# A change to a kernel

A Trainium2 kernel in raw Bass. Each change is traced through the code before it is run; then its result is given, and at the end why.

## The inputs

From the reference program:

~~~python
D_MODEL = 1024
BATCH = 1
SEQ = 1024
DEPTH = 1
CHUNK = 64
EPS = 1e-6
A_WIDTH = 512
CONV_WIDTH_A = 3
N_HEADS = 8
N_KV_HEADS = 2
HEAD_DIM = 64
WINDOW = 128
WINDOW_CHUNKS = WINDOW // CHUNK
SGU_LEN = 128
SGU_GROUPS = 4
SGU_WIDTH = 512
SGU_GROUP_DIM = SGU_WIDTH // SGU_GROUPS
N_BRANCH = 3
BRANCH_WIDTH = 512
D_FF = 2816
CONV_WIDTH_F = 3
SPLIT_SIZES = (A_WIDTH, A_WIDTH, A_WIDTH,
               N_HEADS * HEAD_DIM, N_KV_HEADS * HEAD_DIM, N_KV_HEADS * HEAD_DIM,
               SGU_WIDTH, SGU_WIDTH,
               N_BRANCH * D_MODEL)
D_IN = sum(SPLIT_SIZES)
SPLIT_POINTS = [int(c) for c in np.cumsum(SPLIT_SIZES)[:-1]]
kernel_name = 'hybrid_gated_conv_swa_sgu_convffn'
_drawn_inputs = setup_inputs
def setup_inputs(seed: int = 0) -> dict:
    key = jax.random.key(seed)
    ks = jax.random.split(key, 17)
    f32 = jnp.float32
    nrm = lambda k, shape, scale: jax.random.normal(k, shape, f32) * scale
    return {
        'x': nrm(ks[0], (BATCH, SEQ, D_MODEL), 1.0),
        'mix_norm_g': 1.0 + nrm(ks[1], (DEPTH, D_MODEL), 0.02),
        'w_in': nrm(ks[2], (DEPTH, D_MODEL, D_IN), D_MODEL ** -0.5),
        'b_in': nrm(ks[3], (DEPTH, D_IN), 0.02),
        'conv_a_w': nrm(ks[4], (DEPTH, CONV_WIDTH_A, A_WIDTH), CONV_WIDTH_A ** -0.5),
        'q_norm_g': 1.0 + nrm(ks[5], (DEPTH, HEAD_DIM), 0.02),
        'k_norm_g': 1.0 + nrm(ks[6], (DEPTH, HEAD_DIM), 0.02),
        'attn_sink': nrm(ks[7], (DEPTH, N_HEADS), 0.5),
        'sgu_norm_g': 1.0 + nrm(ks[8], (DEPTH, SGU_WIDTH), 0.02),
        'sgu_w': nrm(ks[9], (DEPTH, SGU_GROUPS, SGU_LEN, SGU_LEN), SGU_LEN ** -0.5),
        'sgu_b': 1.0 + nrm(ks[10], (DEPTH, SGU_GROUPS, SGU_LEN), 0.02),
        'w_branch': nrm(ks[11], (DEPTH, N_BRANCH, BRANCH_WIDTH, D_MODEL), BRANCH_WIDTH ** -0.5),
        'w_out': nrm(ks[12], (DEPTH, D_MODEL, D_MODEL), D_MODEL ** -0.5),
        'ffn_norm_g': 1.0 + nrm(ks[13], (DEPTH, D_MODEL), 0.02),
        'w_up': nrm(ks[14], (DEPTH, D_MODEL, 2 * D_FF), D_MODEL ** -0.5),
        'conv_f_w': nrm(ks[15], (DEPTH, CONV_WIDTH_F, 2 * D_FF), CONV_WIDTH_F ** -0.5),
        'w_down': nrm(ks[16], (DEPTH, D_FF, D_MODEL), D_FF ** -0.5),
    }
def setup_inputs(seed=0):
    import zlib
    import numpy as np
    out = dict(_drawn_inputs(seed))
    spreads = {}
    factors = {'q_norm_g': 8.0,
     'k_norm_g': 8.0,
     'attn_sink': 8.0,
     'sgu_norm_g': 8.0,
     'sgu_b': 8.0,
     'ffn_norm_g': 4.257}
    for name, (base, spread) in spreads.items():
        noise = np.random.default_rng([zlib.crc32(name.encode()), seed]).standard_normal(out[name].shape)
        drawn = base * np.exp(spread * noise) if base else spread * noise
        out[name] = __import__('jax').numpy.asarray(drawn.astype(out[name].dtype))
    for name, factor in factors.items():
        out[name] = (out[name] * factor).astype(out[name].dtype)
    return out
~~~

## The kernel

This version passes the check below. Parts that the changes do not touch are left out, as marked.

~~~python
from contextlib import ExitStack
import concourse.bass as bass
from concourse import mybir
F32 = mybir.dt.float32
F32R = mybir.dt.float32r
ALU = mybir.AluOpType
ACT = mybir.ActivationFunctionType
AX_X = mybir.AxisListType.X
P = 128
S = 1024
D = 1024
KD = D // P
NT = S // P
HALF = 512
BR = 512
KB = BR // P
HD = 64
CHUNK = 64
# ... lines 19 to 21 left out
EPS = 1e-6
SBUF_BYTES = 212800
B_SV, B_K, B_V, B_Q, B_U = 0, 4, 5, 6, 10
B_GC, B_A, B_GA, B_GB, B_OUT, B_FF = 14, 30, 42, 58, 74, 82
C_SV, C_K, C_V, C_Q, C_U, C_GC, C_A, C_GA, C_GB = 0, 4, 5, 6, 10, 14, 22, 34, 42
Z_K, Z_V, Z_Q, Z_U, Z_GC, Z_A, Z_GA, Z_GB, Z_FF = 0, 1, 2, 6, 10, 26, 38, 54, 70
class Count:
    def __init__(self):
        self.n, self.shift = 0, 0
    def up(self):
        self.n += 1
        return self.n + self.shift
# ... lines 34 to 38 left out
def hybrid_layer(nc, x, w_in, bias, w_branch, w_out, w_up, w_down, mix_g, ffn_g, sv_bias, sgu_wt,
                 sgu_b, sgu_g, conv_a, conv_f, q_gain, k_gain, sink, alibi, ident, head_ones, out):
    with ExitStack() as ctx:
        base = nc.sbuf_base
        ctx.enter_context(nc.sbuf_tensor("arena", [P, SBUF_BYTES // 4], F32))
        def at(name, offset, shape, dt=F32):
            size = 4
            for n in shape[1:]:
                size *= n
            assert offset + size <= SBUF_BYTES - 32, (name, offset + size)
            start = (base + 31) // 32 * 32
            return nc.alloc_sbuf_tensor_at(name, shape, dt, offset=start + offset)
        K1 = 1024
        R1, MG, YB, QR = 0, 64 * K1, 96 * K1, 128 * K1
        RING = QR + 46336
        TMP = RING + 24 * K1
        CST = TMP + 8 * K1
        h_hi = at("h_hi", R1, [P, KD, S], F32R)
        h_lo = at("h_lo", R1 + 32 * K1, [P, KD, S], F32R)
        merged = at("merged", MG, [P, KD, S])
        x1 = at("x1", MG, [P, NT, D])
        vhat = at("vhat", MG, [P, NT, BR])
# ... lines 61 to 68 stand in the diff
        wide_y_lo = at("wide_y_lo", YB + 16 * K1, [P, KD, HALF], F32R)
        q = at("q", QR, [P, 4, S])
        v_win = at("v_win", QR + 16384, [P, 16, P])
        k_pad = at("k_pad", QR + 24576, [P, CHUNK + S])
        alibi_sb = at("alibi_sb", QR + 28928, [P, 2, HALF])
        q_st = at("q_st", QR + 33024, [P, 2, 2, 4, CHUNK])
        v_st = at("v_st", QR + 37120, [P, 2, P])
        probs = at("probs", QR + 38144, [P, 2 * HALF])
# ... lines 77 to 83 stand in the diff
        a_conv = at("a_conv", QR + 20480, [P, S])
        a_ch = at("a_ch", QR + 24576, [P, 2 + S])
        a_y = at("a_y", QR + 28928, [P, S])
        wide_q_hi = at("wide_q_hi", QR, [P, KD, HALF], F32R)
        wide_q_lo = at("wide_q_lo", QR + 16384, [P, KD, HALF], F32R)
        x_norm = at("x_norm", QR + 33024, [P, 2, D])
        ffn_g_sb = at("ffn_g_sb", QR + 41216, [P, D])
        wd_hi = at("wd_hi", QR, [P, 2, D], F32R)
        wd_lo = at("wd_lo", QR + 8192, [P, 2, D], F32R)
        up_g = at("up_g", QR + 16384, [P, 2 + S])
        up_v = at("up_v", QR + 20512, [P, 2 + S])
        conv_g = at("conv_g", QR + 24640, [P, S])
        conv_v = at("conv_v", QR + 28736, [P, S])
        raw = at("raw", RING, [P, 2, D])
        ring_hi = at("ring_hi", RING + 8 * K1, [P, 2, D], F32R)
# ... lines 99 to 102 left out
        def small(name, shape):
            t = at(name, place[0], shape)
            n = 4
            for m in shape[1:]:
                n *= m
            place[0] += (n + 31) // 32 * 32
            return t
        ident_sb = small("ident_sb", [P, P])
        ones_sb = small("ones_sb", [P, P])
        bias_sb = small("bias_sb", [P, 50])
        conv_f_sb = small("conv_f_sb", [P, 2 * FF_TILES * 3])
        conv_a_sb = small("conv_a_sb", [P, KB * 3])
        q_gain_sb = small("q_gain_sb", [P, 1])
        q_scale_sb = small("q_scale_sb", [P, 1])
        k_gain_sb = small("k_gain_sb", [P, 1])
        sgu_g_sb = small("sgu_g_sb", [P, SG])
        sink_sb = small("sink_sb", [P, 8])
# ... lines 120 to 126 stand in the diff
        psum = ctx.enter_context(nc.psum_tensor("psum", [P, 8, HALF], F32))
        def pair(n):
            return psum[:, 2 * n:2 * n + 2, :].rearrange("p a b -> p (a b)")
        def sem(name):
# ... lines 131 to 136 stand in the diff
        ffn_g_in = sem("ffn_g_in")
        out_done = sem("out_done")
        w_hi = sem("w_hi")
        w_lo = sem("w_lo")
        z_done = sem("z_done")
        act_z = sem("act_z")
        dve_z = sem("dve_z")
        pair2_read = sem("pair2_read")
        pair3_read = sem("pair3_read")
        squared = sem("squared")
        rs_ready = sem("rs_ready")
        pool_step = sem("pool_step")
        zeroed = sem("zeroed")
        x_norm_ready = sem("x_norm_ready")
        turned = sem("turned")
        turned_hi = sem("turned_hi")
        turned_lo = sem("turned_lo")
        sv_done = sem("sv_done")
        sv_biased = sem("sv_biased")
        sv_gelu = sem("sv_gelu")
# ... lines 157 to 164 stand in the diff
        mixed = sem("mixed")
        y_ready = sem("y_ready")
        y_hi_done = sem("y_hi_done")
        y_lo_done = sem("y_lo_done")
        staged = sem("staged")
        v_staged = sem("v_staged")
# ... lines 171 to 186 left out
        masked = sem("masked")
        merge_add = sem("merge_add")
        dve_step = sem("dve_step")
        block = ctx.enter_context(nc.Block())
        @block.sync
        def _(sp):
            def load(const, per, i, src, width=D):
                slot = const % 2
                if const >= 2:
                    sp.wait_ge(w_lo, const - 1 + per * i)
                sp.dma_start(raw[:, slot, 0:width], src).then_inc(raw_in[slot], 16)
# ... lines 198 to 209 stand in the diff
                full = dst[:, :, :].rearrange("p a b -> p (a b)") if dst is sgu_wt_sb else dst[:, :]
# ... lines 211 to 220 stand in the diff
            for c in range(4, 6):
                load(c, 0, 0, w_in[c])
            sp.wait_ge(sv_biased, NT)
            sp.dma_start(row_sb[:, :], sgu_b.to_broadcast([P, BR])).then_inc(row_in, 16)
            for c in range(6, 10):
                load(c, 0, 0, w_in[c])
            sp.wait_ge(pair3_read, 2)
            sp.dma_start(alibi_sb[:, :, :].rearrange("p a b -> p (a b)"), alibi).then_inc(alibi_in, 16)
            for c in range(10, 14):
                load(c, 0, 0, w_in[c])
            def gate_loads(b0, c0, n):
                with sp.Fori(0, KD) as i:
                    load(b0, 2, i, w_in[c0 + i])
                    load(b0 + 1, 2, i, w_branch[n * KD + i], KB * P)
# ... lines 235 to 242 left out
            sp.wait_ge(m_lo, NT)
            for n in range(4):
                sp.dma_start(x1[:, 2 * n:2 * n + 2, :], x[2 * n * P:(2 * n + 2) * P, :].rearrange("(t p) d -> p t d", p=P)).then_inc(xt_in[n], 16)
            sp.dma_start(ffn_g_sb[:, :], ffn_g.to_broadcast([P, D])).then_inc(ffn_g_in, 16)
            with sp.Fori(0, FF_STEPS) as i:
                load(B_FF, 6, i, w_up[4 * i])
                load(B_FF + 1, 6, i, w_up[4 * i + 1])
                load(B_FF + 2, 6, i, w_up[4 * i + 2])
                load(B_FF + 3, 6, i, w_down[2 * i])
                load(B_FF + 4, 6, i, w_down[2 * i + 1])
                load(B_FF + 5, 6, i, w_up[4 * i + 3])
            for t in range(NT):
                sp.wait_ge(x1_add, 2 * NT + NT * (FF_STEPS - 1) + t + 1)
                sp.dma_start(out[t * P:(t + 1) * P, :], x1[:, t, :]).then_inc(out_done, 16)
            sp.wait_ge(out_done, 16 * NT)
        @block.gpsimd
        def _(pool):
# ... lines 260 to 274 stand in the diff
                for lag, col, width in ((0, 0, D), (2, NT, BR)):
                    t = step - lag
# ... lines 277 to 290 stand in the diff
                    pool.tensor_copy(q_st[rows, g, :, :, :], q[rows, :, bass.ds(i * P, P)].rearrange("p j (c t) -> p c j t", t=CHUNK)).then_inc(staged, 1)
                    pool.wait_ge(staged, 2 * i + g + 1)
            def stage_v(i):
                pool.tensor_copy(v_st[:, :, :], v_win[:, bass.ds(2 * i, 2), :]).then_inc(v_staged, 1)
            stage(0)
            stage_v(0)
# ... lines 297 to 309 left out
        def _(act):
            def hi(const, per, i, dst, tiles=KD):
                slot = const % 2
                act.wait_ge(raw_in[slot], 16 * (const // 2 + 1) + 8 * per * i)
                src = raw[:, slot, 0:tiles * P]
                if len(dst.shape) == 3:
                    src = src.rearrange("p (k n) -> p k n", n=dst.shape[2])
                act.activation(dst, src, ACT.Copy).then_inc(w_hi, 1)
# ... lines 318 to 321 left out
            def rows_squared(src, col):
                act.activation(gate[:, 0:src.shape[1]], src, ACT.Square,
                               accum_out=sumsq[:, col:col + 1]).then_inc(squared, 1)
            n_squared = 0
            for step in range(NT + 2):
                if step < NT:
                    act.wait_ge(xt_in[step % 4], 16 * (step // 4 + 1))
                    if n_squared:
# ... lines 330 to 345 stand in the diff
                    act.activation(vhat[:, t, :], vhat[:, t, :], ACT.Gelu_apprx_tanh).then_inc(sv_gelu, 1)
                    act.wait_ge(sv_gelu, t + 1)
                    act.wait_ge(squared, n_squared)
                    rows_squared(vhat[:, t, :], NT + t)
                    n_squared += 1
            def evac(z, dst, func=ACT.Identity, col=0):
                act.wait_ge(z_done, z + 1)
                return act.activation(dst, pair(z % 2), func, bias=bias_sb[:, col:col + 1])
            def qk_square(n):
# ... lines 355 to 366 stand in the diff
            act.wait_ge(act_z, 1)
            qk_square(0)
            evac(Z_V, v_pad[:, CHUNK:], col=C_V).then_inc(act_z, 1)
            ring_hi_of(B_Q + 1, 0, 0, Z_Q + 1, 0)
            for n in range(4):
                evac(Z_Q + n, q[:, n, :], col=C_Q + n).then_inc(act_z, 1)
# ... lines 373 to 379 stand in the diff
                if n == SG - 1:
                    ring_hi_of(B_GC, 0, 0, Z_GC, 0)
# ... lines 382 to 389 stand in the diff
                def step(i, last):
                    ring_hi_of(b0 + 1, 2, i, z0 + 1, 2, KB)
                    if attention:
                        act.wait_ge(shifted, 2 * i + 2)
                        act.activation(probs[:, :], probs[:, :], ACT.Exp).then_inc(exps, 1)
                        act.activation(sink_e[:, :], sink_e[:, :], ACT.Exp).then_inc(exps, 1)
                    act.wait_ge(z_done, z0 + 1 + 2 * i)
                    act.wait_ge(dve_z, dve0 + i)
                    act.activation(gate[:, :], pair(0), ACT.Sigmoid, bias=bias_sb[:, bass.ds(c0 + i, 1)]).then_inc(act_z, 1)
                    if attention:
                        act.wait_ge(probs_turned, i + 1)
                        act.activation(probs_t[:, :, :].rearrange("p a b -> p (a b)"), pair(3), ACT.Copy).then_inc(probs_t_ready, 1)
# ... lines 402 to 409 left out
            act.wait_ge(pair3_read, 2 + SG + NT)
            for j in range(KB):
# ... lines 412 to 414 left out
                act.wait_ge(dve_z, 15 + 2 * j)
                act.activation(a_c[:, :], pair(z % 2), ACT.Identity, bias=bias_sb[:, C_A + 3 * j:C_A + 3 * j + 1]).then_inc(act_z, 1)
                ring_hi_of(b + 2, 0, 0, z + 2, 0)
                ring_hi_of(b + 3, 0, 0, z + 3, 0)
                act.wait_ge(dve_z, 18 + 2 * j)
                act.activation(y_hi[:, j, :], a_y[:, :], ACT.Copy).then_inc(y_hi_done, 1)
            gates(B_GA, Z_GA, C_GA, 24, lambda: ring_hi_of(B_GB, 0, 0, Z_GB, 0))
            act.wait_ge(z_done, Z_GB)
            for n in range(KB):
                act.activation(y_hi[:, n, :], q[:, n, :], ACT.Copy).then_inc(y_hi_done, 1)
# ... lines 425 to 430 left out
            for t in range(NT):
                act.activation(h_hi[:, :, t * P:(t + 1) * P], merged[:, :, t * P:(t + 1) * P], ACT.Copy).then_inc(m_hi, 1)
# ... lines 433 to 435 left out
            for t in range(NT):
# ... lines 437 to 441 left out
                if t:
                    act.wait_ge(turned, NT + t)
                    act.activation(h_hi[:, :, (t - 1) * P:t * P],
                                   pair(2 + (t - 1) % 2).rearrange("p (k n) -> p k n", n=P), ACT.Copy).then_inc(turned_hi, 1)
            act.wait_ge(turned, 2 * NT)
            act.activation(h_hi[:, :, (NT - 1) * P:], pair(3).rearrange("p (k n) -> p k n", n=P), ACT.Copy).then_inc(turned_hi, 1)
            act.wait_ge(zeroed, 5)
            def up_evac(z, i, dst):
                act.wait_ge(z_done, z + 1 + 4 * i)
                act.activation(dst[:, 2:], pair(z % 2), ACT.Copy).then_inc(act_z, 1)
# ... lines 452 to 454 left out
            def last_val(i):
# ... lines 456 to 458 left out
                act.activation(y_hi[:, 1, :], conv_v[:, :], ACT.Copy).then_inc(y_hi_done, 1)
            def ffn(i, first):
# ... lines 461 to 479 left out
                act.activation(y_hi[:, 0, :], conv_v[:, :], ACT.Copy).then_inc(y_hi_done, 1)
# ... lines 481 to 488 left out
        def _(dve):
            n = Count()
            def lo(const, per, i, dst, part, tiles=KD):
                slot = const % 2
                src = raw[:, slot, 0:tiles * P]
                if len(dst.shape) == 3:
                    src = src.rearrange("p (k n) -> p k n", n=dst.shape[2])
                dve.wait_ge(w_hi, const + 1 + per * i)
                dve.tensor_tensor(dst, src, part.bitcast(F32), ALU.subtract).then_inc(w_lo, 1)
# ... lines 498 to 509 stand in the diff
                    if 0 <= step - lag < NT:
                        seen += 1
                        where[step - lag] = seen
            for step in range(NT + 3):
                if step < NT:
                    t = step
# ... lines 516 to 535 stand in the diff
                if 0 <= t < NT:
# ... lines 537 to 576 stand in the diff
                dve.wait_ge(y_lo_done, k)
            dve.wait_ge(row_in, 32)
            for g in range(SG):
# ... lines 580 to 585 stand in the diff
                dve.wait_ge(mixed, g + 1)
                dve.scalar_tensor_tensor(
                    out=prod[:, :].rearrange("p (a b) -> p a b", b=P), in0=pair(3).rearrange("p (a b) -> p a b", b=P),
                    scalar=sgu_g_sb[:, g:g + 1], in1=row_sb[:, g * P:(g + 1) * P].unsqueeze(1).to_broadcast([P, NT, P]),
                    op0=ALU.mult, op1=ALU.add).then_inc(pair3_read, 1)
                dve.wait_ge(pair3_read, 3 + g)
                dve.wait_ge(act_z, 7 + g)
                dve.tensor_tensor(prod[:, :], prod[:, :], gate[:, :], ALU.mult).then_inc(y_ready, 1)
                split_y(g, prod[:, :], g + 1)
            def merge(i, z0, act0, into):
# ... lines 596 to 598 left out
                if not into:
                    dve.tensor_tensor(row, pair(1), gate[:, :], ALU.mult).then_inc(dve_z, 1)
                    return
                dve.tensor_tensor(prod[:, :], pair(1), gate[:, :], ALU.mult).then_inc(dve_z, 1)
                dve.wait_ge(dve_z, into + i)
                dve.tensor_tensor(row, row, prod[:, :], ALU.add).then_inc(merge_add, 1)
                dve.wait_ge(merge_add, into - 24 + i)
            def softmax_shift(i):
                tiles = probs[:, :].rearrange("p (a b) -> p a b", b=P)
                dve.wait_ge(scores, i + 1)
                dve.tensor_tensor(probs[:, :], pair(2), alibi_sb[:, :, :].rearrange("p a b -> p (a b)"), ALU.add).then_inc(pair2_read, 1)
                dve.wait_ge(pair2_read, 6 + i)
                dve.tensor_reduce(peak[:, :], tiles, AX_X, ALU.max).then_inc(dve_step, 1)
                dve.wait_ge(dve_step, n.up())
                dve.tensor_tensor(peak[:, :], peak[:, :], sink_sb[:, :], ALU.max).then_inc(dve_step, 1)
                dve.wait_ge(dve_step, n.up())
                dve.tensor_tensor(tiles, tiles, peak[:, :].unsqueeze(2).to_broadcast([P, 8, P]), ALU.subtract).then_inc(shifted, 1)
                dve.tensor_tensor(sink_e[:, :], sink_sb[:, :], peak[:, :], ALU.subtract).then_inc(shifted, 1)
                dve.tensor_copy(alibi_sb[:, 0, :], alibi_sb[:, 1, :]).then_inc(dve_step, 1)
                dve.wait_ge(dve_step, n.up())
            def softmax_scale(i):
                tiles = probs[:, :].rearrange("p (a b) -> p a b", b=P)
                dve.wait_ge(exps, 2 * i + 2)
                dve.tensor_reduce(denom[:, :], tiles, AX_X, ALU.add).then_inc(dve_step, 1)
                dve.wait_ge(dve_step, n.up())
                dve.tensor_tensor(denom[:, :], denom[:, :], sink_e[:, :], ALU.add).then_inc(dve_step, 1)
                dve.wait_ge(dve_step, n.up())
                dve.reciprocal(denom[:, :], denom[:, :]).then_inc(dve_step, 1)
                dve.wait_ge(dve_step, n.up())
                dve.tensor_tensor(tiles, tiles, denom[:, :].unsqueeze(2).to_broadcast([P, 8, P]), ALU.mult).then_inc(probs_ready, 1)
            def attention_out(i):
                dve.wait_ge(attended, i + 1)
                for g in range(2):
                    rows = slice(g * HD, (g + 1) * HD)
                    for c in range(2):
                        o = dve.tensor_copy(q[rows, :, bass.ds(i * P + c * CHUNK, CHUNK)],
                                            psum[rows, 6 + c, g * 256:(g + 1) * 256].rearrange("p (j t) -> p j t", t=CHUNK))
                        o.then_inc(pair3_read if g + c == 2 else dve_step, 1)
                for _ in range(3):
                    n.up()
            def gates(b0, z0, act0, into, after, attention=False):
                def step(i, last):
# ... lines 641 to 661 left out
            def taps(dst, src, w, done, between=None):
                dve.tensor_scalar(dst, src[:, 2:], w(2), None, ALU.mult).then_inc(dve_step, 1)
                dve.wait_ge(dve_step, n.up())
                dve.scalar_tensor_tensor(out=dst, in0=src[:, 1:1 + S], scalar=w(1), in1=dst,
                                         op0=ALU.mult, op1=ALU.add).then_inc(dve_step, 1)
                if between:
                    between()
                dve.wait_ge(dve_step, n.up())
                dve.scalar_tensor_tensor(out=dst, in0=src[:, 0:S], scalar=w(0), in1=dst,
                                         op0=ALU.mult, op1=ALU.add).then_inc(done, 1)
            for j in range(KB):
                z, b, col = Z_A + 3 * j, B_A + 3 * j, C_A + 3 * j
# ... lines 674 to 677 left out
                dve.scalar_tensor_tensor(out=a_ch[:, 2:], in0=pair((z + 1) % 2), scalar=bias_sb[:, col + 1:col + 2],
                                         in1=a_c[:, :], op0=ALU.add, op1=ALU.mult).then_inc(dve_z, 1)
                dve.wait_ge(dve_z, 17 + 2 * j)
                taps(a_conv[:, :], a_ch, lambda tap: conv_a_sb[:, 3 * j + tap:3 * j + tap + 1], dve_step)
                dve.wait_ge(dve_step, n.up())
                ring_lo_of(b + 3, 0, 0, z + 3)
                dve.wait_ge(z_done, z + 3)
                dve.scalar_tensor_tensor(out=a_y[:, :], in0=pair(z % 2), scalar=bias_sb[:, col + 2:col + 3],
                                         in1=a_conv[:, :], op0=ALU.add, op1=ALU.mult).then_inc(dve_z, 1)
# ... lines 687 to 692 left out
            def out_lo(first, wide_hi, wide_lo):
                for c in range(4):
                    cols = slice(c * P, (c + 1) * P)
                    lo(first + c, 0, 0, wide_lo[:, :, cols], wide_hi[:, :, cols])
            gates(B_GB, Z_GB, 30, 33, lambda: out_lo(B_OUT, wide_q_hi, wide_q_lo))
            for t in range(NT):
                cols = slice(t * P, (t + 1) * P)
                dve.wait_ge(m_hi, t + 1)
                dve.tensor_tensor(h_lo[:, :, cols], merged[:, :, cols], h_hi[:, :, cols].bitcast(F32), ALU.subtract).then_inc(m_lo, 1)
            out_lo(B_OUT + 4, wide_y_hi, wide_y_lo)
            for half in range(2):
                for t in range(NT):
                    if half == 0 and t % 2 == 0:
                        dve.wait_ge(xt_in[t // 2], 48)
                    dve.wait_ge(o_done, half * NT + t + 1)
                    bank = t % 8 if half == 0 else t % 4
                    dst = x1[:, t, half * HALF:(half + 1) * HALF]
                    dve.tensor_tensor(dst, dst, psum[:, bank, :], ALU.add).then_inc(x1_add, 1)
# ... lines 711 to 714 left out
                    if t >= 2:
                        dve.wait_ge(turned, NT + t - 1)
                    dve.wait_ge(rs_ready, 2 * NT + t + 1)
                    dve.scalar_tensor_tensor(out=x_norm[:, t % 2, :], in0=x1[:, t, :], scalar=rs[:, 2 * NT + t:2 * NT + t + 1],
                                             in1=ffn_g_sb[:, :], op0=ALU.mult, op1=ALU.mult).then_inc(x_norm_ready, 1)
                    if t in (2, 3):
                        ring_lo_of(B_FF + t - 2, 0, 0, Z_FF + t - 2)
                    for r in ([t - 1] if t else []) + ([t] if t == NT - 1 else []):
                        dve.wait_ge(turned_hi, NT + r + 1)
                        cols = slice(r * P, (r + 1) * P)
                        dve.tensor_tensor(h_lo[:, :, cols], pair(2 + r % 2).rearrange("p (k n) -> p k n", n=P),
                                          h_hi[:, :, cols].bitcast(F32), ALU.subtract).then_inc(turned_lo, 1)
            def up_taps(dst, src, c, i, between=None):
                taps(dst[:, :], src, lambda tap: conv_f_sb[:, bass.ds(3 * c + tap + 12 * i, 1)], conv_done, between)
            def inner(r, i):
                dve.wait_ge(silu_done, 2 * i + r + 1)
                dve.tensor_tensor(conv_v[:, :], conv_v[:, :], conv_g[:, :], ALU.mult).then_inc(act_made, 1)
                dve.wait_ge(act_made, 2 * i + r + 1)
                dve.wait_ge(y_hi_done, 3 * KB + 2 * i + r + 1)
                dve.tensor_tensor(y_lo[:, r, :], conv_v[:, :], y_hi[:, r, :].bitcast(F32), ALU.subtract).then_inc(y_lo_done, 1)
# ... lines 735 to 740 left out
            def add_down(i, tiles=range(NT)):
                for t in tiles:
                    dve.wait_ge(d_done, NT * i + t - NT + 1)
                    dve.tensor_tensor(x1[:, t, :], x1[:, t, :], pair(2 + t % 2), ALU.add).then_inc(x1_add, 1)
# ... lines 745 to 773 left out
        def _(pe):
            def product(z, r_hi, r_lo, tiles, halves=(0, 1)):
                s = z % 2
                for k in range(tiles):
                    w = slice(k * P, (k + 1) * P)
                    for part, (weights, moving) in enumerate(((ring_hi, r_hi), (ring_hi, r_lo), (ring_lo, r_hi))):
                        for half in halves:
                            mm = pe.matmul(psum[:, 2 * s + half, :], weights[:, s, w],
                                           moving[:, k, half * HALF:(half + 1) * HALF],
                                           start=(k == 0 and part == 0), stop=(k == tiles - 1 and part == 2))
                return mm
            def rows_product(bank, t, a_hi, a_lo, wide_hi, wide_lo, tiles=KD):
                rows = slice(t * P, (t + 1) * P)
                for k in range(tiles):
                    for part, (a, w) in enumerate(((a_hi, wide_hi), (a_hi, wide_lo), (a_lo, wide_hi))):
                        mm = pe.matmul(psum[:, bank, :], a[:, k, rows], w[:, k, :],
                                       start=(k == 0 and part == 0), stop=(k == tiles - 1 and part == 2))
                return mm
            def turn_rows(dst, src):
# ... lines 793 to 799 stand in the diff
                    if step >= 2:
                        pe.wait_ge(dve_z, step - 1)
                    turn_rows(pair(step % 2), x_in[:, step % 4, :])
                t = step - 1
                if t >= 0:
                    if t == 0:
                        pe.wait_ge(w_lo, 4)
                    pe.wait_ge(dve_z, t + 1)
                    if t >= 2:
                        pe.wait_ge(sv_biased, t - 1)
                    rows_product(4 + t % 2, t, h_hi, h_lo, wide_y_hi, wide_y_lo).then_inc(sv_done, 1)
            def ring(z, before):
                pe.wait_ge(w_lo, z + 5)
                if before:
                    pe.wait_ge(act_z, before)
# ... lines 815 to 833 stand in the diff
                mm.then_inc(v_turned, 1)
            def mix(g):
# ... lines 836 to 863 stand in the diff
                pe.wait_ge(pair2_read, 5 + i)
                for c in range(2):
                    for g in range(2):
                        for j in range(2):
                            o = (2 * g + j) * P
                            mm = pe.matmul(psum[:, 4 + c, o:o + P],
                                           q_st[:, g, c, 2 * j:2 * j + 2, :].rearrange("p j t -> p (j t)"),
                                           k_pad[:, bass.ds(i * P + c * CHUNK, P)], start=True, stop=True)
                mm.then_inc(scores, 1)
            def turn_probs(i):
                pe.wait_ge(probs_ready, i + 1)
                pe.wait_ge(pair3_read, 2 + SG + i)
                for c in range(8):
                    mm = pe.transpose(pair(3)[:, c * P:(c + 1) * P], probs[:, c * P:(c + 1) * P], ident_sb[:, :])
                mm.then_inc(probs_turned, 1)
            def attend(i):
                pe.wait_ge(probs_t_ready, i + 1)
                pe.wait_ge(v_staged, i + 1)
                for c in range(2):
                    for g in range(2):
                        mm = pe.matmul(psum[:, 6 + c, g * 256:(g + 1) * 256], v_st[:, c, :],
                                       probs_t[:, c, g * 256:(g + 1) * 256], start=True, stop=True)
                mm.then_inc(attended, 1)
            def gates(b0, z0, act0, dve0, y0, attention=False):
                with pe.Fori(0, KD) as i:
# ... lines 889 to 892 left out
                    product(z0, h_hi, h_lo, KD).then_inc(z_done, 1)
                    if attention:
                        turn_probs(i)
                    pe.wait_ge(w_lo, b0 + 2 + 2 * i)
                    pe.wait_ge(dve_z, dve0 + i)
                    pe.wait_ge(y_lo_done, y0)
# ... lines 899 to 905 stand in the diff
                        ((act_z, 18 + 2 * i), (dve_z, 15 + 4 * i)), ((dve_z, 16 + 4 * i),), ((act_z, 19 + 2 * i),),
                        ((dve_z, 17 + 4 * i),), ((dve_z, 18 + 4 * i),), ((act_z, 20 + 2 * i),))):
                    pe.wait_ge(w_lo, B_A + c + 1 + 6 * i)
                    for s, v in waits:
                        pe.wait_ge(s, v)
                    product(Z_A + c, h_hi, h_lo, KD).then_inc(z_done, 1)
            pe.wait_ge(dve_z, 23)
# ... lines 913 to 915 left out
            pe.wait_ge(dve_z, 40)
            pe.wait_ge(pair3_read, 2 + SG + NT)
            pe.wait_ge(w_lo, B_OUT + 4)
            for t in range(NT):
                pe.wait_ge(m_lo, t + 1)
                rows_product(t, t, h_hi, h_lo, wide_q_hi, wide_q_lo).then_inc(o_done, 1)
# ... lines 922 to 929 left out
            for t in range(NT):
                pe.wait_ge(x1_add, t + 1 if t < 4 else NT + t - 3)
                rows_product(t % 4, t, h_hi, h_lo, wide_y_hi, wide_y_lo).then_inc(o_done, 1)
                if t:
                    turn_x1(t - 1)
            def up(c, block, i, before):
                pe.wait_ge(w_lo, B_FF + block + 1 + 6 * i)
                pe.wait_ge(act_z, before + 4 * i)
                product(Z_FF + c, h_hi, h_lo, KD).then_inc(z_done, 1)
            def down(i):
                pe.wait_ge(y_lo_done, 3 * KB + 2 * i)
                pe.wait_ge(w_lo, B_FF + 6 * i - 1)
                for t in range(NT):
                    pe.wait_ge(x1_add, NT - 1 + NT * i + t)
                    rows = slice(t * P, (t + 1) * P)
                    for r in range(2):
                        for part, (a, w) in enumerate(((y_hi, wd_hi), (y_hi, wd_lo), (y_lo, wd_hi))):
                            for half in range(2):
                                mm = pe.matmul(psum[:, 4 + 2 * (t % 2) + half, :], a[:, r, rows],
                                               w[:, r, half * HALF:(half + 1) * HALF],
                                               start=(r == 0 and part == 0), stop=(r == 1 and part == 2))
                    mm.then_inc(d_done, 1)
# ... lines 952 to 959 left out
            product(Z_FF, h_hi, h_lo, KD, (1,)).then_inc(z_done, 1)
            product(Z_FF + 1, h_hi, h_lo, KD, (1,)).then_inc(z_done, 1)
# ... lines 962 to 975 left out
def kernel(**inputs):
# ... lines 977 to 983 left out
    half = np.arange(HD)
    cols = [so + np.arange(BR), ko + tile, vo + tile]
# ... lines 986 to 990 left out
    cols = np.concatenate(cols)
# ... lines 992 to 1035 left out
~~~

## The check

Each version is built for the chip and then run in the instruction-level simulator with its race detector on. The run must end, and the outputs must be finite and agree with the reference within bounds. A version can fail by a data race, a semaphore race, a deadlock, NaN or inf, wrong values, a read of memory that it has not written, or a refusal by the build. The simulator fills memory that was never written with NaN and refuses most reads of bytes that still belong to an earlier tile.

## Change 1, to the kernel above

~~~diff
--- before.py
+++ after.py
@@ -61,8 +61,8 @@
         x_in = at("x_in", MG + 16 * K1, [P, 4, D])
         raw_k = at("raw_k", MG + 16 * K1, [P, S])
         square = at("square", MG + 20 * K1, [P, S])
-        mean = at("mean", MG + 24 * K1, [P, S])
-        rstd = at("rstd", MG + 28 * K1, [P, S])
+        meansq_qk = at("meansq_qk", MG + 24 * K1, [P, 5, 2 * NT])
+        rs_qk = at("rs_qk", MG + 25 * K1, [P, 5, 2 * NT])
         y_hi = at("y_hi", YB, [P, KB, S], F32R)
         y_lo = at("y_lo", YB + 16 * K1, [P, KB, S], F32R)
         wide_y_hi = at("wide_y_hi", YB, [P, KD, HALF], F32R)
@@ -77,7 +77,7 @@
         probs_t = at("probs_t", QR + 42240, [P, 2, HALF])
         v_pad = at("v_pad", QR + 28928, [P, CHUNK + S])
         mix_g_sb = at("mix_g_sb", QR + 38144, [P, D])
-        newton = at("newton", QR + 38144, [P, S])
+        rs_wide = at("rs_wide", QR + 38144, [P, 2 * NT, HD])
         row_sb = at("row_sb", QR + 42240, [P, BR])
         sgu_wt_sb = at("sgu_wt_sb", QR + 42240 + 2048, [P, SG, P])
         a_c = at("a_c", QR + 16384, [P, S])
@@ -120,7 +120,7 @@
         peak = small("peak", [P, 8])
         sink_e = small("sink_e", [P, 8])
         denom = small("denom", [P, 8])
-        power = small("power", [P, 1])
+        power = small("power", [P, 2 * NT])
         sumsq = small("sumsq", [P, 3 * NT])
         meansq = small("meansq", [P, 3 * NT])
         rs = small("rs", [P, 3 * NT])
@@ -131,6 +131,7 @@
             return ctx.enter_context(nc.semaphore(name))
         raw_in = [sem(f"raw_in{n}") for n in range(2)]
         xt_in = [sem(f"xt_in{n}") for n in range(4)]
+        norm_in = sem("norm_in")
         c_in = sem("c_in")
         alibi_in = sem("alibi_in")
         row_in = sem("row_in")
@@ -157,8 +158,9 @@
         vhat_ready = sem("vhat_ready")
         qk_sq = sem("qk_sq")
         qk_sum = sem("qk_sum")
-        qk_root = sem("qk_root")
-        qk_ready = sem("qk_ready")
+        qk_mean = sem("qk_mean")
+        qk_rs = sem("qk_rs")
+        qk_turned = sem("qk_turned")
         v_ready = sem("v_ready")
         v_turned = sem("v_turned")
         u_ready = sem("u_ready")
@@ -198,12 +200,16 @@
             def load_x(t):
                 sp.dma_start(x_in[:, t % 4, :], x[t * P:(t + 1) * P, :]).then_inc(xt_in[t % 4], 16)
             load_x(0)
-            sp.dma_start(ident_sb[:, :], ident).then_inc(c_in, 16)
-            sp.dma_start(mix_g_sb[:, :], mix_g.to_broadcast([P, D])).then_inc(c_in, 16)
+            sp.dma_start(ident_sb[:, :], ident).then_inc(norm_in, 16)
+            sp.dma_start(mix_g_sb[:, :], mix_g.to_broadcast([P, D])).then_inc(norm_in, 16)
             load(B_SV, 0, 0, w_in[C_SV])
+            load(B_SV + 1, 0, 0, w_in[C_SV + 1])
             load_x(1)
-            load(B_SV + 1, 0, 0, w_in[C_SV + 1])
+            load(B_SV + 2, 0, 0, w_in[C_SV + 2])
+            load(B_SV + 3, 0, 0, w_in[C_SV + 3])
+            load_x(2)
             sp.dma_start(row_sb[:, :], sv_bias.to_broadcast([P, BR])).then_inc(row_in, 16)
+            load_x(3)
             for dst, src in ((ones_sb, head_ones), (bias_sb, bias), (conv_f_sb, conv_f), (conv_a_sb, conv_a),
                              (q_gain_sb, q_gain), (k_gain_sb, k_gain), (sgu_g_sb, sgu_g),
                              (sgu_wt_sb, sgu_wt)):
@@ -211,10 +217,6 @@
                 sp.dma_start(full, src).then_inc(c_in, 16)
             for b in range(2):
                 sp.dma_start(sink_sb[b * HD:(b + 1) * HD, 0:4], sink[b:b + 1, :].to_broadcast([HD, 4])).then_inc(c_in, 16)
-            load_x(2)
-            load_x(3)
-            load(B_SV + 2, 0, 0, w_in[C_SV + 2])
-            load(B_SV + 3, 0, 0, w_in[C_SV + 3])
             for t in range(4, NT):
                 sp.wait_ge(turned, t - 3)
                 load_x(t)
@@ -260,15 +262,12 @@
             n = Count()
             pool.memset(power[:, :], -0.5).then_inc(pool_step, 1)
             pool.wait_ge(pool_step, n.up())
-            pool.wait_ge(c_in, 16 * 12)
-            pool.memset(sgu_wt_sb[CHUNK:P, :, 0:CHUNK], 0.0).then_inc(masked, 1)
-            pool.wait_ge(masked, 1)
             def row_rs(col, need, width):
                 pool.wait_ge(squared, need)
                 pool.tensor_scalar(meansq[:, col:col + 1], sumsq[:, col:col + 1], 1.0 / width, EPS,
                                    ALU.mult, ALU.add).then_inc(pool_step, 1)
                 pool.wait_ge(pool_step, n.up())
-                pool.tensor_tensor(rs[:, col:col + 1], meansq[:, col:col + 1], power[:, :],
+                pool.tensor_tensor(rs[:, col:col + 1], meansq[:, col:col + 1], power[:, 0:1],
                                    ALU.pow).then_inc(rs_ready, 1)
             order = 0
             for step in range(NT + 2):
@@ -277,14 +276,27 @@
                     if 0 <= t < NT:
                         order += 1
                         row_rs(col + t, order, width)
+            pool.wait_ge(c_in, 16 * 10)
+            pool.memset(sgu_wt_sb[CHUNK:P, :, 0:CHUNK], 0.0).then_inc(masked, 1)
+            pool.wait_ge(masked, 1)
             pool.memset(v_pad[:, 0:CHUNK], 0.0).then_inc(zeroed, 1)
             pool.memset(k_pad[:, 0:CHUNK], 0.0).then_inc(zeroed, 1)
+            def head_rs(m):
+                pool.wait_ge(qk_mean, m + 1)
+                pool.tensor_tensor(rs_qk[:, m, :], meansq_qk[:, m, :], power[:, :], ALU.pow).then_inc(pool_step, 1)
+                pool.wait_ge(pool_step, n.up())
+                if m:
+                    pool.wait_ge(qk_turned, m)
+                pool.tensor_copy(rs_wide[:, :, :], rs_qk[:, m, :].unsqueeze(2).to_broadcast([P, 2 * NT, HD])).then_inc(qk_rs, 1)
+            head_rs(0)
             pool.wait_ge(pair3_read, 2)
             for g in range(2):
                 rows = slice((1 - g) * HD, (2 - g) * HD)
                 pool.memset(q_st[rows, g, :, :, :].rearrange("p c j t -> p (c j t)"), 0.0).then_inc(pool_step, 1)
                 pool.wait_ge(pool_step, n.up())
-            pool.wait_ge(qk_ready, 5)
+            for m in range(1, 5):
+                head_rs(m)
+            pool.wait_ge(pair2_read, 5)
             def stage(i):
                 for g in range(2):
                     rows = slice(g * HD, (g + 1) * HD)
@@ -330,16 +342,16 @@
                         act.wait_ge(squared, n_squared)
                     rows_squared(x_in[:, step % 4, :], step)
                     n_squared += 1
+                t = step - 1
+                if 0 <= t < NT:
+                    act.wait_ge(turned, t + 1)
+                    act.activation(h_hi[:, :, t * P:(t + 1) * P],
+                                   pair(t % 2).rearrange("p (k n) -> p k n", n=P), ACT.Copy).then_inc(turned_hi, 1)
                 if step < 2:
                     for b in (2 * step, 2 * step + 1):
                         hi(b, 0, 0, wide_y_hi[:, :, b * P:(b + 1) * P])
                 if step in (4, 5):
                     ring_hi_of(step, 0, 0, step - 4, 0)
-                t = step - 1
-                if 0 <= t < NT:
-                    act.wait_ge(turned, t + 1)
-                    act.activation(h_hi[:, :, t * P:(t + 1) * P],
-                                   pair(t % 2).rearrange("p (k n) -> p k n", n=P), ACT.Copy).then_inc(turned_hi, 1)
                 t = step - 2
                 if 0 <= t < NT:
                     act.wait_ge(sv_biased, t + 1)
@@ -355,12 +367,7 @@
                 if n:
                     act.wait_ge(qk_sum, n)
                 act.activation(square[:, :], raw_k[:, :] if n == 0 else q[:, n - 1, :], ACT.Square).then_inc(qk_sq, 1)
-            def qk_sqrt(n):
-                act.wait_ge(pair2_read, n + 1)
-                if n:
-                    act.wait_ge(qk_ready, n)
-                act.activation(rstd[:, :], mean[:, :], ACT.Sqrt).then_inc(qk_root, 1)
-            act.wait_ge(c_in, 16 * 12)
+            act.wait_ge(c_in, 16 * 10)
             act.wait_ge(squared, 2 * NT)
             evac(Z_K, raw_k[:, :], col=C_K).then_inc(act_z, 1)
             ring_hi_of(B_Q, 0, 0, Z_Q, 0)
@@ -373,7 +380,6 @@
                 ring_hi_of(B_Q + n + 2, 0, 0, Z_Q + n + 2, 0)
                 act.wait_ge(act_z, 3 + n)
                 qk_square(n + 1)
-                qk_sqrt(n)
             for n in range(SG):
                 if n:
                     act.wait_ge(y_ready, n)
@@ -382,8 +388,6 @@
                 evac(Z_U + n, gate[:, :], ACT.Gelu_apprx_tanh, C_U + n).then_inc(act_z, 1)
                 if n < 2:
                     ring_hi_of(B_U + n + 2, 0, 0, Z_U + n + 2, 0)
-                if n == 0:
-                    qk_sqrt(4)
                 act.wait_ge(y_ready, n + 1)
                 act.activation(y_hi[:, n, :], prod[:, :], ACT.Copy).then_inc(y_hi_done, 1)
             def gates(b0, z0, c0, dve0, after, attention=False):
@@ -498,12 +502,7 @@
             def ring_lo_of(const, per, i, z, tiles=KD):
                 w = tiles * P
                 lo(const, per, i, ring_lo[:, z % 2, 0:w], ring_hi[:, z % 2, 0:w], tiles)
-            dve.wait_ge(c_in, 16 * 12)
-            dve.wait_ge(row_in, 16)
-            dve.tensor_copy(sink_sb[:, 4:8], sink_sb[:, 0:4]).then_inc(dve_step, 1)
-            dve.tensor_scalar(q_scale_sb[:, :], q_gain_sb[:, :], HD ** -0.5, None, ALU.mult).then_inc(dve_step, 1)
-            n.up()
-            dve.wait_ge(dve_step, n.up())
+            dve.wait_ge(norm_in, 32)
             seen, x_rs, v_rs = 0, {}, {}
             for step in range(NT + 2):
                 for lag, where in ((0, x_rs), (2, v_rs)):
@@ -516,20 +515,22 @@
                     dve.wait_ge(rs_ready, x_rs[t])
                     dve.scalar_tensor_tensor(out=x_in[:, t % 4, :], in0=x_in[:, t % 4, :], scalar=rs[:, t:t + 1],
                                              in1=mix_g_sb[:, :], op0=ALU.mult, op1=ALU.mult).then_inc(x_norm_ready, 1)
+                t = step - 1
+                if 0 <= t < NT:
+                    dve.wait_ge(turned_hi, t + 1)
+                    cols = slice(t * P, (t + 1) * P)
+                    dve.tensor_tensor(h_lo[:, :, cols], pair(t % 2).rearrange("p (k n) -> p k n", n=P),
+                                      h_hi[:, :, cols].bitcast(F32), ALU.subtract).then_inc(dve_z, 1)
                 if step < 2:
                     for b in (2 * step, 2 * step + 1):
                         cols = slice(b * P, (b + 1) * P)
                         lo(b, 0, 0, wide_y_lo[:, :, cols], wide_y_hi[:, :, cols])
                 if step in (4, 5):
                     ring_lo_of(step, 0, 0, step - 4)
-                t = step - 1
-                if 0 <= t < NT:
-                    dve.wait_ge(turned_hi, t + 1)
-                    cols = slice(t * P, (t + 1) * P)
-                    dve.tensor_tensor(h_lo[:, :, cols], pair(t % 2).rearrange("p (k n) -> p k n", n=P),
-                                      h_hi[:, :, cols].bitcast(F32), ALU.subtract).then_inc(dve_z, 1)
                 t = step - 2
                 if 0 <= t < NT:
+                    if t == 0:
+                        dve.wait_ge(row_in, 16)
                     dve.wait_ge(sv_done, t + 1)
                     dve.tensor_tensor(vhat[:, t, :], psum[:, 4 + t % 2, :], row_sb[:, :], ALU.add).then_inc(sv_biased, 1)
                 t = step - 3
@@ -537,40 +538,40 @@
                     dve.wait_ge(rs_ready, v_rs[t])
                     dve.tensor_scalar(vhat[:, t, :], vhat[:, t, :], rs[:, NT + t:NT + t + 1], None,
                                       ALU.mult).then_inc(vhat_ready, 1)
+            def qk_means(m):
+                dve.wait_ge(qk_sum, m + 1)
+                src = psum[:, 4 if m in (1, 4) else 6, 0:2 * NT]
+                dve.tensor_scalar(meansq_qk[:, m, :], src, 1.0 / HD, EPS, ALU.mult, ALU.add).then_inc(qk_mean, 1)
             def qk_norm(m):
+                dve.wait_ge(qk_turned, m + 1)
                 raw_t = raw_k[:, :] if m == 0 else q[:, m - 1, :]
                 dst = k_pad[:, CHUNK:] if m == 0 else q[:, m - 1, :]
                 gain = k_gain_sb if m == 0 else q_scale_sb
-                dve.wait_ge(qk_sum, m + 1)
-                dve.tensor_scalar(mean[:, :], pair(2), 1.0 / HD, EPS, ALU.mult, ALU.add).then_inc(pair2_read, 1)
-                dve.wait_ge(qk_root, m + 1)
-                dve.reciprocal(rstd[:, :], rstd[:, :]).then_inc(dve_step, 1)
-                dve.wait_ge(dve_step, n.up())
-                dve.tensor_tensor(newton[:, :], rstd[:, :], rstd[:, :], ALU.mult).then_inc(dve_step, 1)
-                dve.wait_ge(dve_step, n.up())
-                dve.scalar_tensor_tensor(out=newton[:, :], in0=mean[:, :], scalar=-0.5, in1=newton[:, :],
-                                         op0=ALU.mult, op1=ALU.mult).then_inc(dve_step, 1)
-                dve.wait_ge(dve_step, n.up())
-                dve.scalar_tensor_tensor(out=rstd[:, :], in0=newton[:, :], scalar=1.5, in1=rstd[:, :],
-                                         op0=ALU.add, op1=ALU.mult).then_inc(dve_step, 1)
-                dve.wait_ge(dve_step, n.up())
-                dve.scalar_tensor_tensor(out=dst, in0=raw_t, scalar=gain[:, 0:1], in1=rstd[:, :],
-                                         op0=ALU.mult, op1=ALU.mult).then_inc(qk_ready, 1)
+                dve.scalar_tensor_tensor(out=dst, in0=raw_t, scalar=gain[:, 0:1], in1=pair(2),
+                                         op0=ALU.mult, op1=ALU.mult).then_inc(pair2_read, 1)
             def windows(half):
                 dve.wait_ge(v_turned, half + 1)
                 dve.tensor_copy(v_win[:, 8 * half:8 * half + 8, :].rearrange("p a b -> p (a b)"), pair(3)).then_inc(pair3_read, 1)
+            dve.wait_ge(c_in, 16 * 10)
+            dve.tensor_copy(sink_sb[:, 4:8], sink_sb[:, 0:4]).then_inc(dve_step, 1)
+            dve.tensor_scalar(q_scale_sb[:, :], q_gain_sb[:, :], HD ** -0.5, None, ALU.mult).then_inc(dve_step, 1)
+            n.up()
+            dve.wait_ge(dve_step, n.up())
             ring_lo_of(B_Q, 0, 0, Z_Q)
+            qk_means(0)
             ring_lo_of(B_Q + 1, 0, 0, Z_Q + 1)
             qk_norm(0)
             ring_lo_of(B_Q + 2, 0, 0, Z_Q + 2)
             windows(0)
+            qk_means(1)
             ring_lo_of(B_Q + 3, 0, 0, Z_Q + 3)
+            windows(1)
+            qk_means(2)
+            ring_lo_of(B_U, 0, 0, Z_U)
             qk_norm(1)
-            windows(1)
-            ring_lo_of(B_U, 0, 0, Z_U)
+            qk_means(3)
+            ring_lo_of(B_U + 1, 0, 0, Z_U + 1)
             qk_norm(2)
-            ring_lo_of(B_U + 1, 0, 0, Z_U + 1)
-            qk_norm(3)
             def split_y(row, src, k):
                 dve.wait_ge(y_hi_done, k)
                 dve.tensor_tensor(y_lo[:, row, :], src, y_hi[:, row, :].bitcast(F32), ALU.subtract).then_inc(y_lo_done, 1)
@@ -580,6 +581,10 @@
                 if g < 2:
                     ring_lo_of(B_U + g + 2, 0, 0, Z_U + g + 2)
                 if g == 0:
+                    qk_norm(3)
+                if g == 1:
+                    qk_means(4)
+                if g == 2:
                     qk_norm(4)
                 if g == SG - 1:
                     ring_lo_of(B_GC, 0, 0, Z_GC)
@@ -793,7 +798,7 @@
                 for k in range(KD):
                     mm = pe.transpose(dst[:, k * P:(k + 1) * P], src[:, k * P:(k + 1) * P], ident_sb[:, :])
                 mm.then_inc(turned, 1)
-            pe.wait_ge(c_in, 16 * 12)
+            pe.wait_ge(norm_in, 32)
             for step in range(NT + 1):
                 if step < NT:
                     pe.wait_ge(x_norm_ready, step + 1)
@@ -815,19 +820,23 @@
                 product(z, h_hi, h_lo, KD).then_inc(z_done, 1)
             def head_sums(m):
                 pe.wait_ge(qk_sq, m + 1)
-                if m:
-                    pe.wait_ge(pair2_read, m)
-                else:
-                    pe.wait_ge(sv_biased, NT)
-                for half in range(2):
-                    mm = pe.matmul(psum[:, 4 + half, :], ones_sb[:, :], square[:, half * HALF:(half + 1) * HALF],
-                                   start=True, stop=True)
+                for t in range(NT):
+                    mm = pe.matmul(psum[:, 4 if m in (1, 4) else 6, 2 * t:2 * t + 2], square[:, t * P:(t + 1) * P],
+                                   ones_sb[:, ::HD], start=True, stop=True)
                 mm.then_inc(qk_sum, 1)
+            def turn_rs(m):
+                pe.wait_ge(qk_rs, m + 1)
+                for t in range(NT):
+                    mm = pe.transpose(pair(2)[:, t * P:(t + 1) * P],
+                                      rs_wide[:, 2 * t:2 * t + 2, :].rearrange("p a b -> p (a b)"), ident_sb[:, :])
+                mm.then_inc(qk_turned, 1)
             def turn_v(half):
                 pe.wait_ge(act_z, 2)
                 pe.wait_ge(zeroed, 2)
                 if half:
                     pe.wait_ge(pair3_read, half)
+                else:
+                    pe.wait_ge(qk_mean, 1)
                 for c in range(8):
                     first = (8 * half + c) * CHUNK
                     mm = pe.transpose(pair(3)[:, c * P:(c + 1) * P], v_pad[:, first:first + P], ident_sb[:, :])
@@ -836,28 +845,45 @@
                 if g == 0:
                     pe.wait_ge(vhat_ready, NT)
                     pe.wait_ge(masked, 1)
-                pe.wait_ge(pair3_read, 2 + g)
+                    pe.wait_ge(qk_mean, 4)
+                else:
+                    pe.wait_ge(pair3_read, 2 + g)
                 for t in range(NT):
                     mm = pe.matmul(pair(3)[:, t * P:(t + 1) * P], vhat[:, t, g * P:(g + 1) * P], sgu_wt_sb[:, g, :],
                                    start=True, stop=True)
                 mm.then_inc(mixed, 1)
             ring(Z_K, 0)
             ring(Z_V, 0)
+            pe.wait_ge(sv_biased, NT)
+            pe.wait_ge(c_in, 16 * 10)
             head_sums(0)
             ring(Z_Q, 1)
+            turn_rs(0)
             turn_v(0)
             ring(Z_Q + 1, 2)
+            pe.wait_ge(pair2_read, 1)
             head_sums(1)
             turn_v(1)
             ring(Z_Q + 2, 3)
+            pe.wait_ge(pair3_read, 2)
             head_sums(2)
+            turn_rs(1)
             ring(Z_Q + 3, 4)
+            pe.wait_ge(qk_mean, 3)
             head_sums(3)
+            pe.wait_ge(pair2_read, 2)
+            turn_rs(2)
             ring(Z_U, 5)
-            head_sums(4)
+            pe.wait_ge(pair2_read, 3)
+            turn_rs(3)
             for g in range(SG):
                 if g:
                     ring(Z_U + g, 5 + g)
+                if g == 1:
+                    pe.wait_ge(pair2_read, 4)
+                    head_sums(4)
+                if g == 2:
+                    turn_rs(4)
                 mix(g)
             def score_two(i):
                 pe.wait_ge(staged, 2 * i + 2)
@@ -899,7 +925,6 @@
                     product(z0 + 1, y_hi, y_lo, KB).then_inc(z_done, 1)
                     if attention:
                         attend(i)
-            pe.wait_ge(qk_ready, 5)
             gates(B_GC, Z_GC, 10, 8, SG, attention=True)
             with pe.Fori(0, 2) as i:
                 for c, waits in enumerate((
~~~

### Trace

1. Hunks in order.
- `mean`, `rstd` become `meansq_qk` (MG+24K) and `rs_qk` (MG+25K), [P,5,16], 320 B each.
- `newton` becomes `rs_wide` [P,16,64], 4096 B at QR+38144.
- `power` widens to [P,16].
- New semaphores `norm_in`, `qk_mean`, `qk_rs`, `qk_turned`; `qk_root`, `qk_ready` go.
- SP: `ident`, `mix_g` move to `norm_in`; loads reordered.
- Pool: masking moved later, `head_rs` added, `qk_ready` replaced by `pair2_read`.
- ACT: `h_hi` copy moved ahead of `hi`; `qk_sqrt` removed.
- DVE: prologue moved, `h_lo` ahead of `lo`, `qk_means`, new `qk_norm`, new order.
- PE: `head_sums` into bank 4 or 6, `turn_rs` into banks 4-5, new waits.

2. Semaphore totals. `c_in`: 8 constants plus 2 sink DMAs = 160 = `16 * 10`. `norm_in`: 2 DMAs, waited at 32. `row_in` 16 is now waited at `t == 0`, before the first `row_sb` read. `pair2_read` still reaches 5 before attention, now from `qk_norm(0..4)`, matching `5 + i` and `6 + i`. Every DMA wait is a full count.

3. Can the new load order block? `load(2)` waits `w_lo` 1 and `load(3)` waits `w_lo` 2, ahead of `load_x(2)`. ACT step 0 needs only x0 and blocks 0, 1; DVE step 0 then gives `w_lo` 1, 2. Step 1: ACT squares x1 (already issued), waits `turned` 1, copies, runs `hi(2)`, `hi(3)`. DVE waits `turned_hi` 1, then `lo(2)`, `lo(3)`. PE step 1 turns tile 1 before `w_lo` 4. No cycle forms. Bytes MG+24K belong to `x_in` slots 2 and 3 first; `qk_means(0)` follows `qk_sum` 1, after every turn. Correction: 24K-26K is slot 2 only; the order holds either way. `rs_wide` replaces `mix_g_sb`, last read in DVE step 7, before `qk_mean` 1 via `turned`.

4. Values. `head_sums`: `square[:, t*P:(t+1)*P]` stationary, `ones_sb[:, ::HD]` moving, columns 0 and 64, gives [tokens, 2 heads] at columns 2t, 2t+1. Each matmul has `start=True, stop=True`. The Trainium skill, "PSUM — Partial Sum Buffer", states that the start flag clears bits and not data, so all 16 columns survive. `rs_wide[:, 2t:2t+2, :]` transposed puts head h on partitions 64h..64h+63, tokens along columns, the layout of `raw_t`. `ones_sb` is covered by `pe.wait_ge(c_in, 16 * 10)`. `qk_norm` has one PSUM tensor input. Pool touches SBUF only.

5. PE against DVE, for progress. DVE order: lo6, means0, lo7, norm0, lo8, win0, means1, lo9, win1, means2, lo10, norm1, means3, lo11, norm2, lo12, norm3.
- `turn_rs(0)` needs `qk_rs` 1, from means0 after `head_sums(0)`.
- `head_sums(1)` needs `pair2_read` 1 (norm0) and `qk_sq` 2. lo7 needs z_done for K and V only.
- `head_sums(2)` needs `pair3_read` 2 (win1), after means1, lo9 and `turn_v(1)`; all are earlier on PE.
- `turn_rs(1)`: pool passes `pair3_read` 2, then `head_rs(1)`.
- `ring(Z_Q + 3)` needs `w_lo` 10 (lo9). `head_sums(3)` needs means2.
- `turn_rs(2)` needs norm1, after lo10, whose `hi(10)` follows ACT's evac of Q2. 
- `ring(Z_U, 5)` needs lo10; `turn_rs(3)` needs norm2, after lo11, whose `hi(11)` follows the evac of Q3.
- ACT `qk_square(4)` waits `qk_sum` 4, given by `head_sums(3)`.
- g=1: `ring(Z_U + 1, 6)` needs lo11; `pair2_read` 4 comes from norm3. lo12 needs `hi(12)`, after the evac of U0. Norm3 precedes DVE's `mixed` wait.
- g=1 on DVE: lo13, means4 after `head_sums(4)`. g=2: `ring(Z_U + 2)` needs lo12, `turn_rs(4)`, norm4.
The waits inside `ring_hi_of` are left out. Each printed wait has an earlier producer.

6. Banks 4-5, writer against reader.
- `turn_rs(0)` after `sv_biased` NT.
- `head_sums(1)` after norm0 (`pair2_read` 1).
- `turn_rs(1)` overwrites sums 1: `qk_rs` 2 implies `qk_mean` 2.
- `turn_rs(2)` waits 2, `turn_rs(3)` waits 3, `head_sums(4)` waits 4.
- `turn_rs(4)`: `qk_rs` 5 implies `qk_mean` 5.
- `score_two(0)` waits 5.
Each write has its reader behind it.

7. Bank 6. `turn_v(0)` waits `qk_mean` 1. `turn_v(1)` waits `pair3_read` 1. `head_sums(2)` waits 2. `head_sums(3)` waits `qk_mean` 3. `mix(0)` waits `qk_mean` 4, and win1's read of bank 7 is covered by the earlier `pair3_read` 2. Is means1 on bank 4 concurrent with `turn_v(1)`? That writes banks 6-7, other banks. Means2 on bank 6 runs beside `turn_rs(1)` on 4-5; means3 beside `turn_rs(2)`; means4 beside `mix(1)` on 6-7. No shared bank.

8. `rs_wide` reuse. `head_rs(m)` waits `qk_turned` m before overwriting; `turn_rs(m)` waits `qk_rs` m+1. `probs` takes the same bytes in `softmax_shift(0)`, after `scores` 1, after `pair2_read` 5 and so after `turn_rs(4)`. The pool `Count` rises once per `pool_step` increment in `head_rs`. `power` is fully written by the memset.

9. In-place write of `q`. Does `qk_norm(m)` overwrite `q[:, m-1, :]` while ACT's square reads it? The chain `qk_sq` m+1, `qk_sum`, `qk_mean`, `qk_rs`, `qk_turned` m+1 orders it. `square` is rewritten only after `qk_sum` n. Pool's `stage(0)` waits `pair2_read` 5, which counts all five norms. The removed PE `qk_ready` wait guarded `k_pad`; `score_two` waits `pair2_read` 5 itself.

10. Moved masking. `pool.memset(sgu_wt_sb...)` follows `c_in` 160 and `mix(0)` waits `masked` 1. The `v_pad` and `k_pad` memsets still come after the `row_rs` loop, and `turn_v` waits `zeroed` 2. `q_st` memsets follow `pair3_read` 2. `q_scale_sb` is written and waited on before norm1.

11. Semaphore ambiguity. Can `pair3_read` 2 be met by different increments? Only win0 and win1 precede `mixed` 1, which depends on `head_rs(2)` on pool... correction: `mix(0)` follows `turn_rs(3)`, hence `head_rs(3)`, which pool runs after its own wait for 2. `qk_mean`, `qk_rs`, `qk_turned` each have one incrementing engine. `bias_sb` on ACT is behind `c_in` 160. `conv` and `sgu_g` reads on DVE follow its `c_in` wait.

12. Legality. `ALU.pow` on pool widens from one to 16 columns with equal shapes. The pool copy reads a step-0 broadcast source, and the matmul streams a step-64 fp32 operand of two columns, a step inside the row. The Trainium skill does not say how the builder treats either. SBUF growth is 32 B for `power`; the total cannot be formed from the printed lines.

13. Weighing. No cycle, unordered access or unwritten read emerged. The riskiest new access is `turn_rs(1)` overwriting bank 4 while means1 may read it, closed by `pe.wait_ge(qk_rs, m + 1)` through `pool.wait_ge(qk_mean, m + 1)`. Residual risk lies in `pow` accuracy without the Newton step under gains of 8, and in the builder's view of the new operands. The forecast is a pass.

Verdict before the run: it passes the check (chance of passing: 77 in 100).

### Result

The version failed with a data race.

~~~text
RaceCondition: Serialization hazard (Pool instruction with Q7 core 4 writing SBUF partitions 64-79 then Pool instruction with Q7 core 0 writing SBUF partitions 64-79): the earlier instruction is Pool instruction #38 and engine Pool is only synchronized with Pool instructions through #37 when the current instruction issues; two Q7 cores both reading, or both writing, the same 16 SBUF partitions at the same time can corrupt data and hang the Pool engine (seen on trn2 hardware). Make the Pool engine wait for the earlier instruction's completion before it issues the current one.
Earlier instruction:
I-499 :  PL TensorTensor wait:S[pool_step]>=17 out=[dt.float32@rs_111_set+15:[[24, 128], [1, 1]]] in=[dt.float32@meansq_110_set+15:[[24, 128], [1, 1]], dt.float32@power_108_set:[[16, 128], [1, 1]]] op=AluOpType.pow  update:S[rs_ready]++1
Current instruction:
I-501 :  PL Memset wait:S[c_in]>=160 out=[dt.float32@sgu_wt_sb_75_set+32768:[[512, 64], [128, 4], [1, 64]]] mode=Const constant=0  update:S[masked]++1
~~~

## Trying a fix

The message names two Pool instructions on partitions 64-79. The earlier is the last `ALU.pow` of `row_rs`, over 128 partitions from partition 0, so core 4 writes 64-79. The current one is the memset of `sgu_wt_sb[CHUNK:P, :, 0:CHUNK]`, which starts at partition 64, so its core 0 writes 64-79. The pow increments `rs_ready`, which Pool never waits on there; the `pool_step` wait at 17 covers only the `tensor_scalar`, and `c_in` counts DMAs. Moving the masking memset below the `row_rs` loop set it off; before, it followed a completed memset. Pool must wait for all `2 * NT` = 16 `rs_ready` increments before the memset, which keeps the move. The `q_st` memset at partition 64 after `head_rs(0)` is already ordered: `pair3_read` 2 follows `qk_norm(0)`, `qk_turned` 1 and `qk_rs` 1.

~~~diff
--- before.py
+++ after.py
@@ -277,4 +277,5 @@
                         order += 1
                         row_rs(col + t, order, width)
+            pool.wait_ge(rs_ready, 2 * NT)
             pool.wait_ge(c_in, 16 * 10)
             pool.memset(sgu_wt_sb[CHUNK:P, :, 0:CHUNK], 0.0).then_inc(masked, 1)
~~~

The loop issues exactly 16 pow instructions, eight for `x_in` and eight for `vhat`, each adding one to `rs_ready`, so the wait is reached by Pool's own earlier work and cannot deadlock. It orders the last pow before the memset. No memory or count changes. The later switch to `stage(0)` is covered by `pair2_read` 5, which follows `qk_rs` 5. What remains is a hidden fault in the new PSUM order or operands; a pass is likely. Chance of passing: 85 in 100.

The patched version passed the check.

The run confirms the patch: one wait, and the check passes; the patched version was not run on a chip. It cures the fault with a real ordering and gives up only the overlap of the memset with the last `pow`. "covers only the `tensor_scalar`" is inexact: the 17 increments of `pool_step` are the `power` memset and 16 `tensor_scalar` calls, and the wait for all of them also covers the 15 earlier pows, as "through #37" in the message shows. The printed code shows no further place to mend.

## Why change 1 failed

The deciding rule comes from the message: two Q7 cores must not both read, or both write, the same 16 partitions at once; here both write, and in different tensors. In the passing kernel the masking memset stood behind `pool.wait_ge(pool_step, n.up())`, and `pool.wait_ge(masked, 1)` closed it behind.

The Trainium skill, "GPSIMD Engine Reference", agrees that consecutive Pool instructions are no barrier between cores. The message reports corruption and hangs seen on trn2.

The trace in hindsight. Step 10 visited the right line and closed it too early: "`pool.memset(sgu_wt_sb...)` follows `c_in` 160 and `mix(0)` waits `masked` 1." That checks the DMA that fills `sgu_wt_sb` and the matmul that reads it. It does not look at the instruction now in front of the memset on Pool, and so takes Pool's issue order as sufficient between different tensors.

The printed code showed the gap. `row_rs` ends with `.then_inc(rs_ready, 1)`, and in the failing version no Pool wait on `rs_ready` stands between the loop and the memset. The two instructions also start at different partitions, 0 and `CHUNK`.

Step 13's "No cycle, unordered access or unwritten read emerged" therefore missed an unordered access, and its riskiest access, `turn_rs(1)` on bank 4, is not what the message reports. The semaphore totals in step 2 (160, 32, five `pair2_read` increments) and the 32 B of growth in step 12 hold on recount.

To carry over. When a change moves, adds or removes a Pool instruction or a wait on Pool, compare the start partitions of the operands of each Pool instruction with those of the Pool instructions before it that no wait has yet covered. Where two different cores would both write or both read the same 16 partitions, even in different tensors, or one would read what the other writes, check for a wait that follows the earlier instruction's completion, directly or through other engines. A wait on a count that does not depend on that completion, such as `c_in` here, does not order them.
